# A change to a kernel

A Trainium2 kernel in Tile. Each change is traced through the code before it is run; then its result is given, and at the end why.

## The inputs

From the reference program:

~~~python
D_MODEL = 1024
BATCH = 1
SEQ = 2048
DEPTH = 2
DEC_BATCH = 1
DEC_SEQ = 32
PAST_LEN = 4096
CHUNK = 64
N_A_LAYERS = DEPTH // 2
N_B_LAYERS = DEPTH - N_A_LAYERS
A_HEADS = 8
A_DK = 128
A_DV = 128
A_QK = A_HEADS * A_DK
A_VW = A_HEADS * A_DV
CONV_W = 4
CONV_DIM = 2 * A_QK + A_VW
A_IN = CONV_DIM + A_VW + 2 * A_HEADS
B_Q_HEADS = 16
B_KV_HEADS = 4
B_GROUP = B_Q_HEADS // B_KV_HEADS
B_HD = 64
B_QW = B_Q_HEADS * B_HD
B_KVW = B_KV_HEADS * B_HD
B_IN = 2 * B_QW
WINDOW = 128
WINDOW_CHUNKS = WINDOW // CHUNK
ROPE_DIMS = B_HD // 4
ROPE_THETA = 500000.0
DN_ALPHA = (2 * DEPTH) ** 0.25
DN_BETA = (8 * DEPTH) ** -0.25
LN_EPS = 1e-5
RMS_EPS = 1e-6
kernel_name = 'yoco_gdn_swa_sink_stream_step'
_drawn_inputs = setup_inputs
def setup_inputs(seed: int = 0) -> dict:
    key = jax.random.key(seed)
    ks = jax.random.split(key, 24)
    def nrm(k, shape, scale):
        return jax.random.normal(k, shape, jnp.float32) * scale
    cache_rows = min(WINDOW, PAST_LEN)
    dt = jnp.exp(jax.random.uniform(ks[9], (N_A_LAYERS, A_HEADS), jnp.float32,
                                    minval=math.log(1e-3), maxval=math.log(1e-1)))
    return {
        'x_prompt': nrm(ks[0], (BATCH, SEQ, D_MODEL), 1.0),
        'x_sample': nrm(ks[1], (DEC_BATCH, DEC_SEQ, D_MODEL), 1.0),
        'state_delta': nrm(ks[2], (N_A_LAYERS, DEC_BATCH, A_HEADS, A_DK, A_DV), A_DK ** -0.5),
        'state_conv': nrm(ks[3], (N_A_LAYERS, DEC_BATCH, CONV_W - 1, CONV_DIM), 1.0),
        'cache_k': nrm(ks[4], (DEC_BATCH, cache_rows, B_KV_HEADS, B_HD), 1.0),
        'cache_v': nrm(ks[5], (DEC_BATCH, cache_rows, B_KV_HEADS, B_HD), 1.0),
        'a_w_in': nrm(ks[6], (N_A_LAYERS, D_MODEL, A_IN), D_MODEL ** -0.5),
        'a_conv_w': nrm(ks[7], (N_A_LAYERS, CONV_W, CONV_DIM), CONV_W ** -0.5),
        'a_log': jnp.log(jax.random.uniform(ks[8], (N_A_LAYERS, A_HEADS), jnp.float32, minval=1.0, maxval=16.0)),
        'a_dt_bias': dt + jnp.log(-jnp.expm1(-dt)),
        'a_norm_w': 1.0 + nrm(ks[10], (N_A_LAYERS, A_DV), 0.02),
        'a_w_out': nrm(ks[11], (N_A_LAYERS, A_VW, D_MODEL), (A_VW ** -0.5) * DN_BETA),
        'a_ln_g': 1.0 + nrm(ks[12], (N_A_LAYERS, D_MODEL), 0.02),
        'a_ln_b': nrm(ks[13], (N_A_LAYERS, D_MODEL), 0.02),
        'b_w_kv': nrm(ks[14], (D_MODEL, 2 * B_KVW), D_MODEL ** -0.5),
        'b_w_in': nrm(ks[15], (N_B_LAYERS, D_MODEL, B_IN), D_MODEL ** -0.5),
        'b_sinks': nrm(ks[16], (N_B_LAYERS, B_Q_HEADS), 0.5),
        'b_w_out': nrm(ks[17], (N_B_LAYERS, B_QW, D_MODEL), (B_QW ** -0.5) * DN_BETA),
        'b_ln_g': 1.0 + nrm(ks[18], (N_B_LAYERS, D_MODEL), 0.02),
        'b_ln_b': nrm(ks[19], (N_B_LAYERS, D_MODEL), 0.02),
    }
def setup_inputs(seed=0):
    import zlib
    import numpy as np
    out = dict(_drawn_inputs(seed))
    spreads = {}
    factors = {'a_norm_w': 8.0,
     'a_ln_g': 2.879,
     'a_ln_b': 2.677,
     'b_sinks': 64.0,
     'b_ln_g': 8.416,
     'b_ln_b': 8.252}
    for name, (base, spread) in spreads.items():
        noise = np.random.default_rng([zlib.crc32(name.encode()), seed]).standard_normal(out[name].shape)
        drawn = base * np.exp(spread * noise) if base else spread * noise
        out[name] = __import__('jax').numpy.asarray(drawn.astype(out[name].dtype))
    for name, factor in factors.items():
        out[name] = (out[name] * factor).astype(out[name].dtype)
    return out
~~~

## The kernel

This version passes the check below. Parts that the changes do not touch are left out, as marked.

~~~python
import itertools
import math
import types
from contextlib import ExitStack
import numpy as np
import concourse.bass as bass
import concourse.tile as tile
from concourse import mybir
F32 = mybir.dt.float32
F32R = mybir.dt.float32r
I32 = mybir.dt.int32
AF = mybir.ActivationFunctionType
# ... lines 13 to 75 left out
        self.tc, self.nc, self.I, self.O, self.T, self.G = tc, tc.nc, I, O, T, G
# ... lines 77 to 119 left out
        nc, I, T, G, big, one = self.nc, self.I, self.T, self.G, self.big, self.one
# ... lines 121 to 199 left out
        nc, I = self.nc, self.I
# ... lines 201 to 320 left out
    V = nc.vector
# ... lines 322 to 329 left out
    V.tensor_tensor(out=x, in0=abT[:, :, 0:8], in1=bcast(dtb), op=ALU.add)
    V.scalar_tensor_tensor(out=e, in0=x, scalar=-1.0, in1=x, op0=ALU.mult, op1=ALU.min)
    nc.scalar.activation(e, e, AF.Exp)
    V.tensor_scalar(out=s, in0=e, scalar1=2.0, scalar2=None, op0=ALU.add)
    V.reciprocal(out=s, in_=s)
    V.tensor_tensor(out=s, in0=s, in1=e, op=ALU.mult)
    V.tensor_tensor(out=w, in0=s, in1=s, op=ALU.mult)
    V.tensor_scalar(out=r, in0=w, scalar1=1.0 / 15.0, scalar2=None, op0=ALU.mult)
    for c in (13, 11, 9, 7, 5, 3):
        V.scalar_tensor_tensor(out=r, in0=r, scalar=1.0 / c, in1=w, op0=ALU.add, op1=ALU.mult)
    V.tensor_scalar(out=r, in0=r, scalar1=1.0, scalar2=2.0, op0=ALU.add, op1=ALU.mult)
    V.tensor_tensor(out=r, in0=r, in1=s, op=ALU.mult)
    V.scalar_tensor_tensor(out=r, in0=x, scalar=0.0, in1=r, op0=ALU.max, op1=ALU.add)
    V.scalar_tensor_tensor(out=r, in0=r, scalar=-1.0, in1=bcast(al), op0=ALU.mult, op1=ALU.mult)
    nc.gpsimd.memset(G["ekd"][:, NTT - 1, :], 0.0)
    nc.scalar.activation(w, abT[:, :, 8:16], AF.Exp, scale=-1.0)
    V.tensor_scalar(out=w, in0=w, scalar1=1.0, scalar2=None, op0=ALU.add)
    V.reciprocal(out=G["cc"], in_=w)
# ... lines 348 to 361 left out
    V.tensor_tensor(out=gl, in0=gl, in1=gc, op=ALU.subtract)
    nc.scalar.activation(G["ekd"][:, 0:NTT - 1, :], gl[:, 0:NTT - 1, :], AF.Exp)
    nc.scalar.activation(G["ekd"][:32, NTT - 1, :], gl[:32, NTT - 1, :], AF.Exp)
    V.tensor_scalar(out=G["ngc"][:], in0=gc, scalar1=-1.0, scalar2=None, op0=ALU.mult)
# ... lines 366 to 375 left out
    V = nc.vector
# ... lines 377 to 379 left out
    V.tensor_scalar(out=ei, in0=xi, scalar1=23, scalar2=None, op0=ALU.logical_shift_right)
    V.tensor_scalar(out=mi, in0=xi, scalar1=0x7FFFFF, scalar2=0x3F800000, op0=ALU.bitwise_and, op1=ALU.bitwise_or)
    V.tensor_copy(s[:], ei)
    V.tensor_scalar(out=e[:], in0=s[:], scalar1=-127.0, scalar2=math.log(2.0), op0=ALU.add, op1=ALU.mult)
    V.tensor_tensor(out=out, in0=out, in1=e[:], op=ALU.add)
    V.tensor_scalar(out=s[:], in0=m[:], scalar1=1.0, scalar2=None, op0=ALU.add)
    V.reciprocal(out=s[:], in_=s[:])
    V.scalar_tensor_tensor(out=s[:], in0=m[:], scalar=-1.0, in1=s[:], op0=ALU.add, op1=ALU.mult)
    V.tensor_tensor(out=m[:], in0=s[:], in1=s[:], op=ALU.mult)
    V.tensor_scalar(out=r[:], in0=m[:], scalar1=1.0 / 15.0, scalar2=None, op0=ALU.mult)
    for c in (13, 11, 9, 7, 5, 3):
        V.scalar_tensor_tensor(out=r[:], in0=r[:], scalar=1.0 / c, in1=m[:], op0=ALU.add, op1=ALU.mult)
    V.tensor_scalar(out=r[:], in0=r[:], scalar1=1.0, scalar2=2.0, op0=ALU.add, op1=ALU.mult)
    V.tensor_tensor(out=r[:], in0=r[:], in1=s[:], op=ALU.mult)
    V.tensor_tensor(out=out, in0=out, in1=r[:], op=ALU.add)
def norms(nc, G, parts, sel, kind, one, pt):
    V = nc.vector
# ... lines 397 to 403 left out
    V.tensor_scalar(out=x[:].rearrange("p (t h) -> p t h", h=H), in0=pv.rearrange("p h t -> p t h"),
                    scalar1=4e-6, scalar2=None, op0=ALU.add)
    xv = x[:].rearrange("p (t h) -> p t h", h=H)
    if kind == 0:
        V.tensor_scalar(out=G["eq"][:], in0=xv, scalar1=128.0 * RMS_EPS, scalar2=None, op0=ALU.mult)
# ... lines 409 to 411 left out
    V.scalar_tensor_tensor(out=G["hn"][:], in0=xv, scalar=0.5, in1=rv, op0=ALU.mult, op1=ALU.mult)
    V.reciprocal(out=x[:], in_=x[:])
    V.tensor_tensor(out=G["cc"], in0=G["cc"], in1=xv, op=ALU.mult)
    V.tensor_tensor(out=G["ekd"][:], in0=G["ekd"][:], in1=G["cc"], op=ALU.mult)
    add_log(nc, G["ngc"][:].rearrange("p t h -> p (t h)"), G["cc"].rearrange("p t h -> p (t h)"), one, 128, w)
def newton_steps(nc, pool, x, y, n, w, tag):
    V = nc.vector
    t = pool.tile([128, w], F32, tag=tag + "_t", name=tag + "_t")
    V.tensor_scalar(out=y[:n].bitcast(I32), in0=x[:n].bitcast(I32), scalar1=1, scalar2=None,
                    op0=ALU.logical_shift_right)
    yield
    V.tensor_scalar(out=y[:n].bitcast(I32), in0=y[:n].bitcast(I32), scalar1=-1, scalar2=0x5F3759DF,
                    op0=ALU.mult, op1=ALU.add)
    yield
    for _ in range(3):
        V.scalar_tensor_tensor(out=t[:n], in0=x[:n], scalar=-0.5, in1=y[:n], op0=ALU.mult, op1=ALU.mult)
        yield
        V.tensor_tensor(out=t[:n], in0=t[:n], in1=y[:n], op=ALU.mult)
        yield
        V.scalar_tensor_tensor(out=y[:n], in0=t[:n], scalar=1.5, in1=y[:n], op0=ALU.add, op1=ALU.mult)
        yield
def newton_column(nc, pool, x, y, n, tag):
    V = nc.vector
    t = pool.tile([128, 1], F32, tag=tag + "_t", name=tag + "_t")
    h = pool.tile([128, 1], F32, tag=tag + "_h", name=tag + "_h")
    V.tensor_scalar(out=y[:n].bitcast(I32), in0=x[:n].bitcast(I32), scalar1=1, scalar2=None,
                    op0=ALU.logical_shift_right)
    yield
    V.tensor_scalar(out=y[:n].bitcast(I32), in0=y[:n].bitcast(I32), scalar1=-1, scalar2=0x5F3759DF,
                    op0=ALU.mult, op1=ALU.add)
    yield
    V.tensor_scalar(out=h[:n], in0=x[:n], scalar1=-0.5, scalar2=None, op0=ALU.mult)
    yield
    for _ in range(3):
        V.tensor_scalar(out=t[:n], in0=h[:n], scalar1=y[:n, 0:1], scalar2=y[:n, 0:1], op0=ALU.mult, op1=ALU.mult)
        yield
        V.tensor_scalar(out=y[:n], in0=t[:n], scalar1=1.5, scalar2=y[:n, 0:1], op0=ALU.add, op1=ALU.mult)
# ... lines 449 to 456 left out
class LateGate:
# ... lines 458 to 499 left out
    def plan(self, order, first, whole):
        self.todo = [(name, m) for m in range(16)
                     for name in ("WH", "WL", "GA0", "GA1", "GA2", "GA3", "gth", "gz1", "gz2")]
        self.whole, self.shift = whole, whole - first - dict(order)["GA3"]
# ... lines 504 to 526 left out
"""
    def __init__(self, tc, es, I, O, T, G):
        self.nc, self.I, self.O, self.T, self.G = tc.nc, I, O, T, G
# ... lines 530 to 609 left out
    def turned(self, ch):
# ... lines 611 to 629 left out
    def late(self, ch, j):
# ... lines 631 to 713 left out
    def products(self, ch, pool, name, q, lhs, rhs, n):
# ... lines 715 to 717 left out
    def recall(self, ch, q):
        n, S = ch.n, ch.S[q]
        self.products(ch, self.pc, "ks", q, lambda j: ch.k[:, q * 4 + j, :n], lambda j: S[:, j, :], n)
# ... lines 721 to 723 left out
    def changes(self, ch, q):
        n = ch.n
        self.products(ch, self.pc, "vp", q, lambda j: self.u[:n, q * 4 + j, :n], lambda j: ch.vn[q][:n, j, :], n)
# ... lines 727 to 748 left out
    def gain(self, ch, q):
        n = ch.n
        self.products(ch, self.pc, "sp", q, lambda j: ch.kd[q][:n, j, :], lambda j: ch.vs[q][:n, j, :], 128)
# ... lines 752 to 787 left out
    def steps(self):
        D = Delta
        S = {"LE": lambda c: self.load(c, "E"), "Lgb": lambda c: self.load(c, "gb"), "Lk": lambda c: self.load(c, "k"),
             "NB": self.gather, "TT": self.unit, "L": self.turned, "SPR1": self.spread, "SPR2": self.spread_back,
# ... lines 792 to 797 left out
        for j in range(3):
            S[f"T{j + 1}"] = lambda c, j=j: self.late(c, j)
# ... lines 800 to 827 left out
    def run(self, chunks, S, gate, second, side, done):
        order = [(t[:t.index("+")], int(t[t.index("+") + 1:])) for t in self.ORDER.split()]
        steps, last = self.steps(), len(chunks) - 1
        for c, ch in enumerate(chunks):
            ch.split = self.SPLIT[c > self.OPEN]
            ch.S, ch.last = (self.S if ch.pool is None else S), ch.pool is not None or c == last
        gate.plan(order, self.FIRST + 2, self.WHOLE)
        gate.begin()
        for i in range(self.FIRST, last + 4):
# ... lines 837 to 841 left out
            for p, (name, off) in enumerate(order):
# ... lines 843 to 880 left out
class Ahead(Delta):
    BUFS = 1
    def __init__(self, tc, es, left, I, O, T, G):
        self.nc, self.I, self.O, self.T, self.G = tc.nc, I, O, T, G
# ... lines 885 to 890 left out
    def inverses(self, chunks):
# ... lines 892 to 901 left out
        for ch, tmp in zip(chunks, tmps):
# ... lines 903 to 913 left out
            self.turned(tmp)
# ... lines 915 to 956 left out
def add_products(nc, r, glo, ps, cs, n):
    V = nc.vector
    V.scalar_tensor_tensor(out=r[:n, cs], in0=r[:n, cs], scalar=ALPHA, in1=ps[:n], op0=ALU.mult, op1=ALU.add)
    if n <= 64:
        second = glo[:].bitcast(F32).rearrange("p k t -> p (k t)")[:n, cs]
        nc.scalar.copy(second, ps[n:2 * n])
        V.tensor_tensor(out=r[:n, cs], in0=r[:n, cs], in1=second, op=ALU.add)
class OutNorm:
# ... lines 965 to 994 left out
    def tile(self, parts, r, n):
        nc, V = self.nc, self.nc.vector
# ... lines 997 to 999 left out
        for c in range(2):
            cs = slice(c * 512, c * 512 + 512)
            ps = self.bank(c)
            for k in range(KC):
                out_products(nc, ps, ghi, glo, (w[0][:, k, cs], w[1][:, k, cs]), k, n)
                if k % 2 == 1:
                    yield (4 if n <= 64 else 6) * 0.227
            add_products(nc, r, glo, ps, cs, n)
            V.bn_stats(out=st[:n, c, :], in_=r[:n, cs])
        self.stats = st
    def scaled(self, r, n, st):
        nc, V = self.nc, self.nc.vector
        mv = self.two.tile([128, 2], F32, tag="mv", name="mv")
        V.bn_aggr(out=mv[:n], in_=st[:n])
        ve = self.two.tile([128, 1], F32, tag="ve", name="ve")
        V.tensor_scalar(out=ve[:n], in0=mv[:n, 1:2], scalar1=LN_EPS, scalar2=None, op0=ALU.add)
# ... lines 1016 to 1018 left out
        V.tensor_scalar(out=nb[:n], in0=mv[:n, 0:1], scalar1=rs[:n, 0:1], scalar2=-1.0, op0=ALU.mult, op1=ALU.mult)
        return lambda: nc.scalar.activation(r[:n], r[:n], AF.Identity, bias=nb[:n, 0:1], scale=rs[:n, 0:1])
    def affine(self, r, n, st):
        V, tabs = self.nc.vector, self.tabs
        V.tensor_tensor(out=r[:n], in0=r[:n], in1=tabs[0][:n], op=ALU.mult)
        V.tensor_tensor(out=r[:n], in0=r[:n], in1=tabs[1][:n], op=ALU.add)
class O1:
    def __init__(self, tc, es, I, O, T, G):
        self.nc, self.I, self.T, self.G = tc.nc, I, T, G
        self.on = OutNorm(tc, es, "o1", "left", I, "a", 2, T["wo"])
        self.steps, self.room = 0, None
    def fetch(self, c0, row, n):
        return self.on.fetch(self.T["g"][c0 // 128, :, :, :n], n)
    def rows(self, c0, row, n):
        return self.on.rows(self.I["x"][row:row + n, :], n)
    def affine(self, last, c0, row, n):
        self.on.affine(*last)
        self.nc.sync.dma_start(self.T["h"][row:row + n, :], last[0][:n])
    def turned(self, h, c0, row, n):
        hT = self.room().rearrange("p a b -> p (a b)")
        self.nc.vector.transpose(hT[:n], h[:n])
        rows = self.T["hT"].rearrange("h (c j) t -> j (h c) t", j=32)
        for a in range(0, n, 32):
            self.nc.sync.dma_start(rows[:, :, c0 + a:c0 + a + 32],
                                   hT[a:a + 32].rearrange("j (c i) -> j c i", i=32))
    def tiles(self, tiles, ready, more):
        on, last, parts, beside = self.on, None, [], ()
        for t in tiles[:2]:
            while not ready(t):
                yield 1.0
            g = self.fetch(*t)
            yield 0.0
            parts.append(on.low(g, on.cast(g, t[2]), t[2]))
        r = self.rows(*tiles[0])
        yield 0.0
        high, coming = None, ()
        for i, t in enumerate(tiles):
            beside = itertools.chain(beside, more(i))
            if i + 1 == len(tiles):
                yield from (out for out in beside if out)
            for j, out in enumerate(on.tile(parts.pop(0), r, t[2])):
                yield out
                next(beside, None)
                if j == 0 and last:
                    normalise = on.scaled(*last)
                elif j == 1:
                    if last:
                        normalise()
                    for c in coming:
                        parts.append(on.low(g, high, c[2]))
                    coming = tiles[i + 2:i + 3]
                    for c in coming:
                        while not ready(c):
                            yield 1.0
                        g = self.fetch(*c)
                elif j == 3 and last:
                    self.affine(last, *tiles[i - 1])
                elif j == 4 and last:
                    self.turned(last[0], *tiles[i - 1])
                if j == 6 and i + 1 < len(tiles):
                    following = self.rows(*tiles[i + 1])
            for c in coming:
                high = on.cast(g, c[2])
            last, r = (r, t[2], on.stats), following
        on.scaled(*last)()
        self.affine(last, *tiles[-1])
        self.turned(last[0], *tiles[-1])
        yield from more(len(tiles))
class P2:
    K, V, Q, Z = 0, 2, 4, 12
    FETCH, SUM, CAST, SUB, STEPS = 12, 5, 3, 2, 2
    EARLY, LATE = 4, 2
    HELD = 5
    PAIRS = (1, 2), (3, 4)
    RAWS, KEPT = 6, 3
    def __init__(self, tc, right, front, spare, I, O, T, G):
        self.tc, self.nc, self.I, self.O, self.T = tc, tc.nc, I, O, T
        self.ident = G["ident"]
        self.res0 = new_pool(tc, right, "p2_res0", 1, side="right")
        self.wk = new_pool(tc, right, "p2_wk", 11, side="right")
        self.ring = [new_pool(tc, right, "p2_wa", 1, side="right")]
        self.raws = [new_pool(tc, right, "p2_raw", 1, side="right")]
        self.ring.append(new_pool(tc, front, "p2_wb", 1, side="right"))
        self.raws.append(new_pool(tc, spare, "p2_raw2", 1, side="right"))
        self.wsums = new_pool(tc, spare, "p2_sums", 1, side="right")
# ... lines 1104 to 1110 stand in the diff
        self.px = new_pool(self.tc, left, "p2_px", 2, PSUM, side="left")
        self.pz = new_pool(self.tc, left, "p2_pz", 2, PSUM, side="left")
        self.py = new_pool(self.tc, left, "p2_py", 2, PSUM, side="left")
        self.load_tables()
    def out(self):
        return self.wk.tile([128, TB], F32, tag="o", name="o")
    def raw_act(self, src):
        t = self.wk.tile([128, TB], F32, tag="o", name="act_raw")
        self.nc.sync.dma_start(t[:], src)
        return t
    def load0(self, a):
        if a == 0:
            self.x0 = tuple(self.res0.tile([128, KC, TB], F32R, tag=t, name=t) for t in ("act_hi", "act_lo"))
        h, l = self.x0
        raws = [(k, self.raw_act(self.T["hT"][k, :, 0:TB])) for k in (a, a + 1)]
        for _ in range(4):
            yield
        for k, t in raws:
            self.nc.scalar.copy(h[:, k, :], t[:])
            self.rest(self.nc.gpsimd, l[:, k, :], t[:], h[:, k, :])
    @staticmethod
    def rest(P, lo, raw, hi):
        P.tensor_tensor(out=lo, in0=raw, in1=hi, op=ALU.subtract)
    def fetch(self, unit):
        for n, i in enumerate(unit.tiles):
            q = unit.slots[n]
            t = self.raws[q // self.KEPT > 0].tile([128, KC, 128], F32, tag=f"raw{q}", name="w_raw")
            self.nc.sync.dma_start(t[:], self.I["b_w"][i])
            unit.raws.append(t)
    def cast(self, p, j):
        pool = self.ring[j // self.EARLY]
        p.w = tuple(pool.tile([128, 4, 128], F32R, tag=f"{t}{j}", name=t) for t in ("w_hi", "w_lo"))
        (self.nc.gpsimd.tensor_copy if self.late else self.nc.scalar.copy)(p.w[0][:], p.src())
    ACTS = ("b11", "b21", "t2", "t1", "t3", "t4", "b22")
    def first_loads(self):
        self.begin(0, [self.raw_act] * 5)
    def first_pair(self, spare):
        self.acts = new_pool(self.tc, spare, "p2_act", self.HELD, side="right")
        for _ in range(self.HELD):
            self.bring(self.take_act)
    def operands(self):
        self.x = {n: tuple(self.res.tile([128, 4, TB], F32R, tag=n + t, name=n + t) for t in "hl") for n in self.ACTS}
    def take_act(self, src):
        t = self.acts.tile([128, TB], F32, tag="a", name="act_raw")
        self.nc.sync.dma_start(t[:], src)
        return t
    def presum(self, pair, load, pace, slices=range(4), hold=0):
        c, d = self.PAIRS[pair]
        P, T = self.nc.gpsimd, self.T
        for k in slices:
            b11, b12, b22, b21 = [load(T["hT"][i, :, b * TB:(b + 1) * TB])
                                  for i, b in ((k, c), (k, d), (4 + k, d), (4 + k, c))]
            for _ in range(pace):
                yield
            for j, (a, b, o) in enumerate(((b12, b11, b11), (b22, b12, b12), (b22, b11, b22), (b21, b22, b21))):
                P.tensor_tensor(out=o[:], in0=a[:], in1=b[:], op=ALU.subtract)
                for _ in range(pace // 2):
                    yield
            for _ in range(hold):
                yield
            for n, t in (("t1", b11), ("t3", b12), ("t2", b22), ("t4", b21)):
                self.nc.sync.dma_start(T["sums"][pair, int(n[1]) - 1, k], t[:])
                for _ in range(pace // 4):
                    yield
    def source(self, pair, name, k):
        c, d = self.PAIRS[pair]
        if name[0] == "t":
            return self.T["sums"][pair, int(name[1]) - 1, k]
        i, b = {"b11": (k, c), "b21": (4 + k, c), "b22": (4 + k, d)}[name]
        return self.T["hT"][i, :, b * TB:(b + 1) * TB]
    def begin(self, pair, loads):
        self.parts = [(pair, name, k) for name in self.ACTS for k in range(4)]
        self.coming = []
        for load in loads:
            self.bring(load)
    def bring(self, load):
        if self.parts:
            self.coming.append((self.load(*self.parts.pop(0), load), load))
    def load(self, pair, name, k, load):
        return load(self.source(pair, name, k))
# ... lines 1191 to 1208 left out
    def product(unit, n, src, rhs, ps, start, stop, after=None, sum=None, act=None):
# ... lines 1210 to 1225 left out
    def group(self, i, pair):
        c, d = self.PAIRS[pair]
        nc, V, P, f = self.nc, self.nc.vector, self.nc.gpsimd, self.scale(i)
# ... lines 1229 to 1259 left out
        def after7():
            copied("u3")
            self.delay(lambda: added("Z", "u3", i + 1, d), 1)
        def new(act, n, src, name, start, after=None, sum=None):
# ... lines 1264 to 1280 left out
    def plan(self, first, between, late, late_ps):
        def singles(tiles, ps):
            return [p for i in tiles for p in self.single(i, ps)]
        one, a = self.groups(0)
        two, b = self.groups(1)
        between = singles(between, self.ps)
        last = singles([self.Z + 1], self.ps)
        for n in a:
            self.then(a[n], self.operand(1, a[n].act[1]))
        early = [*singles(first, self.ps), *one, between[0], a["P4"], a["P3"], *between[1:], *two, last[0], b["P4"],
                 b["P3"], last[1]]
        late = singles(late, late_ps)
        self.main = self.stream(early + late, len(early) - 4)
        self.left = 2 * len(early)
# ... lines 1295 to 1303 left out
        p.after = after
# ... lines 1305 to 1310 left out
    def fetches(self, products, kept):
        used, when, uses = {}, {}, {}
        for j, p in enumerate(products):
# ... lines 1314 to 1316 left out
        for j, p in enumerate(products):
# ... lines 1318 to 1331 left out
    def stream(self, products, kept):
        n = len(products)
        self.have = set()
        when = self.fetches(products, kept)
        for p in range(-self.FETCH, n):
            for u in when.get(p, ()):
                self.fetch(u)
            if 0 <= p + self.SUM < n and products[p + self.SUM].sum:
                products[p + self.SUM].sum()
            if 0 <= p + self.CAST < n:
                self.cast(products[p + self.CAST], (p + self.CAST + self.EARLY - n) % self.slots)
            if 0 <= p + self.SUB < n:
                q = products[p + self.SUB]
                self.rest(self.sub, q.w[1][:], q.src(), q.w[0][:])
            if p < 0:
                yield 0.0
                continue
            if products[p].act:
                while products[p].act not in self.have:
                    next(self.side, None)
                next(self.beside, None)
            yield from self.multiply(products[p])
            if products[p].after:
                products[p].after()
            for _ in range(self.STEPS):
                next(self.side, None)
            self.settle(self.now)
            self.now += 1
            yield 1.13
    late = False
    now, later, side, beside = 0, (), iter(()), iter(())
    def settle(self, until):
        due, self.later = ([x for x in self.later if (x[0] <= until) == d] for d in (True, False))
        for _, f in sorted(due, key=lambda x: x[0]):
            f()
    def finish_all(self):
        while self.later:
            self.settle(self.now)
            self.now += 1
    def delay(self, f, n):
        self.later = [*self.later, (self.now + n, f)]
    def out_weights(self):
        nc, I, T, w = self.nc, self.I, self.T, D // 2
        for _ in range(8):
            yield
        for k in range(KC):
            for c in (slice(0, w), slice(w, D)):
                t = self.tab.tile([128, 2, w], F32R, tag="wo", name="wo_parts")
                raw = t[:, 1].bitcast(F32)
                nc.sync.dma_start(raw, I["b_w_out"][k][:, c])
                self.delay(lambda t=t, raw=raw: nc.scalar.copy(t[:, 0], raw), 2)
                self.delay(lambda t=t, raw=raw: self.rest(nc.gpsimd, t[:, 1], raw, t[:, 0]), 3)
                self.delay(lambda t=t, k=k, c=c: nc.sync.dma_start(
                    T["wob"][:, k, :, c].rearrange("a p d -> p a d"), t[:].bitcast(F32)), 5)
                for _ in range(8):
                    yield
    def multiply(self, p):
        nc, (hi, lo), (xh, xl) = self.nc, p.w, p.rhs()
        ps = p.ps()
        for k in range(4):
            nc.tensor.matmul(ps, hi[:, k, :], xh[:, k, :], start=p.start and k == 0, stop=False, skip_group_check=True)
            nc.tensor.matmul(ps, hi[:, k, :], xl[:, k, :], start=False, stop=False, skip_group_check=True)
            nc.tensor.matmul(ps, lo[:, k, :], xh[:, k, :], start=False, stop=p.stop and k == 3, skip_group_check=True)
            if k == 1:
                yield 1.13
    def scale(self, i):
        return 1.0 if i < self.Q else 0.125 if i < self.Z else 0.5
    def finish(self, c, i, b):
        nc, T, ts = self.nc, self.T, slice(b * TB, b * TB + TB)
        if i < self.V:
            turned = 64 if i == 0 else 0
            dst = T["bk"].rearrange("p (a s r) n -> s (p a) r n", a=2, s=4)
            self.regroup(c, i, ts, [dst[2 * i + s][:, :, ts] for s in range(2)], turned)
        elif i < self.Q:
            self.delay(lambda: self.turn(c, i - self.V, b), 2)
        elif i < self.Z:
            p, s = divmod(i - self.Q, 4)
            dst = T["bq"][p * 4:p * 4 + 4].rearrange("t (a s r) n -> s (t a) r n", a=2, s=4)[s][:, :, ts]
            self.regroup(c, i - 2, ts, [dst], 0 if s else 128)
        else:
            t = self.out()
            self.delay(lambda: nc.scalar.activation(t[:], c[:], AF.Tanh), 1)
            self.delay(lambda: nc.vector.scalar_tensor_tensor(out=c[:], in0=t[:], scalar=1.0, in1=c[:], op0=ALU.add,
                                                              op1=ALU.mult), 3 if self.late else 2)
            self.delay(lambda: nc.sync.dma_start(T["bz"][i - self.Z, :, ts], c[:]), 4 if self.late else 3)
    def regroup(self, c, j, ts, dst, turned):
        nc, row = self.nc, self.T["rows"][j]
        later = self.rope(c, turned) if turned else 1
        self.delay(lambda: nc.sync.dma_start(row[:, ts], c[:]), later)
        n = 128 // len(dst)
        for m, d in enumerate(dst):
            src = row[m * n:m * n + n, ts].rearrange("(g r) n -> g r n", r=16)
            self.delay(lambda d=d, src=src: nc.sync.dma_start(d, src), later + 5)
    def load_tables(self):
        if self.turned:
# ... lines 1427 to 1443 stand in the diff
        rows = self.T["bv"][b * TB:(b + 1) * TB, half * 128:half * 128 + 128]
        rows = rows.rearrange("(b i) (a j) -> a i b j", i=32, j=32)
        def store(a):
            s = slice(32 * a, 32 * a + 32)
            nc.sync.dma_start(rows[a], t[s].rearrange("i (b j) -> i b j", j=32))
        for a in range(4):
            self.delay(lambda a=a: store(a), 1 + a)
class Attention:
    EARLY = 4
    LATE = 5
    def __init__(self, tc, left, I, O, T, G):
        self.tc, self.nc, self.I, self.O, self.T, self.G = tc, tc.nc, I, O, T, G
        nc, V = tc.nc, tc.nc.vector
        L = "left"
        self.one = one = new_pool(tc, left, "t_one", 1, side=L)
        self.two = new_pool(tc, left, "t_two", 3, side=L)
        self.thr = new_pool(tc, left, "t_thr", 4, side=L)
        self.first = new_pool(tc, left, "t_wo", 1, side=L)
        self.ps_s = new_pool(tc, left, "t_ps", 1, PSUM, side=L)
        self.ps_t = new_pool(tc, left, "t_pt", 2, PSUM, side=L)
        self.ps_o = new_pool(tc, left, "t_po", 1, PSUM, side=L)
        self.kT = one.tile([128, 2, NP], F32, tag="kT", name="kT")
        self.vd = one.tile([128, 32, 2, 64], F32, tag="vd", name="vd")
        self.sinks = G["sinks"]
        self.S = [self.ps_s.tile([128, 2, 2, 256], F32, tag=f"S{p}", name="S") for p in range(2)]
        self.w = []
        self.held = {}
        self.pend = []
        self.data = {}
    def weights(self, pool, a, z):
        w = pool.tile([128, 2, z - a, D], F32R, tag="wo", name="wo")
        self.w += [w[:, :, k] for k in range(z - a)]
        for k in range(a, z):
            self.nc.sync.dma_start(w[:, :, k - a].bitcast(F32), self.T["wob"][:, k].rearrange("a p d -> p a d"))
            yield
    def early_weights(self):
        return self.weights(self.first, 0, self.EARLY)
    def middle_weights(self, left):
        return self.weights(new_pool(self.tc, left, "t_wo2", 1, side="left"), self.EARLY, self.LATE)
    def open_right(self, right):
        tc, I = self.tc, self.I
        R = "right"
        self.oone = new_pool(tc, right, "u_one", 1, side=R)
        self.otwo = new_pool(tc, right, "u_two", 2, side=R)
    def load_late(self):
        drain(self.weights(self.oone, self.LATE, KC))
        yield
        self.tabs = ln_tables(self.nc.sync, self.oone, self.I["b_ln_g"], self.I["b_ln_b"])
    def load_keys(self, a, z):
        self.nc.sync.dma_start(self.kT[:, :, a * 64:z * 64],
                               self.T["bk"][:, :, a * 64:z * 64].rearrange("a p t -> p a t"))
    def load_values(self, a, z):
        src = self.T["bv"][0:NP, :].rearrange("(c k) (h x) -> k c h x", k=64, h=2)
        for i in range(2):
            self.nc.sync.dma_start(self.vd[i * 64:i * 64 + 64, a:z].rearrange("k c p d -> k c (p d)"), src[:, a:z, i])
    turns = 0
    def next_bank(self):
        self.turns += 1
        return self.out_bank(self.turns % 2)
    def out_bank(self, i):
        return self.ps_o.tile([128, 512], F32, tag=("oa", "ob")[i], name="ot")
    def place_sinks(self, p, units, n, sinks):
        if self.held.get(p) != (n, sinks):
            self.held[p] = n, sinks
            src = self.sinks[:, sinks:sinks + 2 * units].rearrange("r (h u) t -> r h u t", h=2)
            self.nc.scalar.copy(self.S[p][:, :, :units, n - 1:n + 1], src)
    def open_softmax(self, S):
        x = types.SimpleNamespace(S=S, n=S.shape[3])
        x.e = self.thr.tile([128, 2, S.shape[2], 193], F32, tag="e", name="e", bufs=2)
        x.P = self.thr.tile([128, 2, 384], F32, tag="P", name="P", bufs=3)
        x.nm, x.sm = (self.thr.tile([128, 2, S.shape[2]], F32, tag=t, name=t)[:] for t in ("nm", "sm"))
        return x
    def largest(self, x):
        self.nc.vector.tensor_reduce(out=x.nm, in_=x.S, axis=AX.X, op=ALU.max, negate=True)
    def exps(self, x):
        for h in range(2):
            for u in range(x.S.shape[2]):
                self.nc.scalar.activation(x.e[:, h, u, :x.n], x.S[:, h, u, :], AF.Exp, bias=x.nm[:, h, u:u + 1],
                                          scale=1.0, accum_out=x.sm[:, h, u:u + 1])
    def inverse(self, x):
# ... lines 1524 to 1537 left out
        nc, V, pool = self.nc, self.nc.vector, self.otwo
# ... lines 1539 to 1551 left out
    def product(self, x, c, part):
        cs = slice(c * 512, c * 512 + 512)
        if part == 0:
            x.ps = self.out_bank(c)
        for k in range(part * KC // 2, (part + 1) * KC // 2):
            out_products(self.nc, x.ps, x.ghi, x.glo, (self.w[k][:, 0, cs], self.w[k][:, 1, cs]), k, x.n)
    def added(self, x, c):
        cs = slice(c * 512, c * 512 + 512)
        add_products(self.nc, x.r, x.glo, x.ps, cs, x.n)
    def stats(self, x, c):
        cs = slice(c * 512, c * 512 + 512)
        self.nc.vector.bn_stats(out=x.st[:x.n, c, :], in_=x.r[:x.n, cs])
# ... lines 1564 to 1585 left out
    def tail(self, x):
# ... lines 1587 to 1592 left out
        for c, r, cs in rows:
            nc.scalar.activation(r, r, AF.Identity, bias=nm[:n, 0:1], scale=1.0)
            nc.gpsimd.tensor_tensor(out=r, in0=r, in1=tabs[0][:n, cs], op=ALU.mult)
        drain(steps)
        for c, r, cs in rows:
            V.scalar_tensor_tensor(out=r, in0=r, scalar=x.rs[:n, 0:1], in1=tabs[1][:n, cs], op0=ALU.mult, op1=ALU.add)
            (nc.sync, nc.scalar)[c].dma_start(self.O["y"][x.t0:x.t0 + n, cs], r)
# ... lines 1600 to 1632 left out
    def sampled_copies(self, pt, trs):
        for half, tr in enumerate(trs):
# ... lines 1635 to 1679 left out
    def turned(self, n, P):
# ... lines 1681 to 1718 left out
    def run(self, gates, opened):
# ... lines 1720 to 1746 left out
        def turn(i, p):
            x = P.pop((i, p))
            pts[i, p] = self.turned(order[i], x) if i < last else self.sampled_turned(x)
# ... lines 1750 to 1891 left out
    def rest(self):
        self.give(1e9)
def program(tc, I, O, T, G):
    nc = tc.nc
    left, right, mid = ExitStack(), ExitStack(), ExitStack()
    p1 = P1(tc, left, right, mid, I, O, T, G)
    p1.qkv()
    z = p1.z((0, 1, 2), p1.ps, nc.gpsimd, p1.w24)
    with tc.manual_schedule(engines={ET.PE, ET.DVE}):
        for a, b in ((2, 5), (2, 4), (1, 4)):
            for _ in range(a):
                next(p1.tail)
            for _ in range(b):
                next(z)
        drain(p1.tail)
    nc.sync.dma_start(O["conv"][:, :, :], p1.convo[:])
    mid.close()
    zp = new_pool(tc, left, "p1_z", 2, side="left")
    p1.room = zp, ("zth", "z")
    chunks = [Chunk(NP, NS)] + [Chunk(t * 128, 128) for t in range(16)]
    chunks[0].pool = zp
    ahead = Ahead(tc, mid, left, I, O, T, G).inverses(chunks[:2])
    next(ahead)
    p1.parts = new_pool(tc, mid, "p1_wo", 2, side="right"), "wo_parts"
    with tc.manual_schedule(engines={ET.PE, ET.DVE}):
        for _ in range(18):
            next(z)
        for i, _ in enumerate(ahead):
            if i < 8 or i % 2:
                next(z, None)
            if i % 16 == 8:
                next(p1.wo, None)
        drain(z)
        drain(p1.wo)
    w = p1.first_gate(nc.gpsimd)
    raw = p1.late_raw(zp, 1)
    mid.close()
    right.close()
    delta = Delta(tc, right, I, O, T, G)
    S = delta.sampled(zp)
    sent = set()
    o1 = []
    def side(o):
        if o is None:
            left.close()
            o1.append(O1(tc, left, I, O, T, G))
            o1[0].room = lambda: delta.four.tile([128, KC, 128], F32, tag="k", name="hT", bufs=Delta.BUFS)[:]
        else:
            next(o1[0].on.rest, None)
            if o1[0].steps == 16:
                o1[0].on.tabs = o1[0].on.tables()
            o1[0].steps += 1
    def outputs():
        tiles = [(t * 128, t * 128, min(128, NT - t * 128)) for t in range(NTT)]
        yield from o1[0].tiles(tiles, lambda t: t[0] in sent, more)
    def more(i):
        if 3 <= i < 6:
            for _ in range(4):
                next(p2[0].main)
                yield
        elif 6 <= i < 10:
            yield from p2[0].load0(2 * i - 12)
        elif 11 <= i < 15:
            yield from p2[0].presum(0, p2[0].raw_act, 2, (i - 11,), 3)
        elif i == 16:
            p2[0].first_loads()
            yield from p2[0].go(4)
        elif i == 17:
            yield from p2[0].go(8)
    p2 = []
    second = Filler(outputs())
    def done(ch):
        sent.add(ch.t0)
    with tc.manual_schedule(engines={ET.PE, ET.DVE, ET.Activation}):
        delta.run(chunks, S, LateGate(p1, zp, w, raw), second, side, done)
    right.close()
    front, spare = ExitStack(), ExitStack()
    p2.append(P2(tc, right, front, spare, I, O, T, G))
    last = ExitStack()
    hp = new_pool(tc, last, "o1_hT", 2, side="right")
# ... lines 1972 to 1978 stand in the diff
    p2 = p2[0]
    with tc.manual_schedule(engines={ET.PE, ET.DVE, ET.Activation, ET.Pool, ET.SP}):
        p2.first_pair(spare)
        left.close()
        p2.open_left(left)
        p2.sub = nc.vector
        p2.operands()
        p2.build()
        p2.beside = p2.out_weights()
        drain(p2.go(p2.left))
        p2.finish_all()
        p2.late = True
    left.close()
    spare.close()
    att = Attention(tc, left, I, O, T, G)
    later.append(att)
    def gates():
        for m in range(14):
            next(p2.main)
            next(p2.main)
            if m == 4:
                att.load_keys(12, 32)
                att.load_values(12, 32)
                early = att.early_weights()
            elif m == 6:
                next(early)
            elif m == 8:
                drain(early)
            elif m == 10:
                front.close()
                drain(att.middle_weights(left))
            yield
        drain(p2.main)
        p2.finish_all()
        yield
    def opened():
        right.close()
        att.open_right(right)
        late_weights = att.load_late()
        next(late_weights)
        first = att.finish(*att.pend.pop(0))
        drain(late_weights)
        att.load_keys(0, 6)
        att.load_values(0, 6)
        return first
    with tc.manual_schedule(engines={ET.PE, ET.DVE, ET.Activation, ET.Pool, ET.SP}):
        att.load_keys(6, 12)
        att.start(8)
        att.load_values(6, 12)
        att.start(10)
        att.gate(8)
        att.gate(10)
        att.run(gates(), opened)
    left.close()
    right.close()
def make_consts(tc, I, pool):
    nc = tc.nc
    G = {}
    G["ident"] = pool.tile([128, 128], F32, tag="ident", name="ident")
    nc.sync.dma_start(G["ident"][:], I["ident"])
    raw = pool.tile([128, 12], F32, tag="sinks", name="sinks")
    for i in range(2):
        nc.sync.dma_start(raw[i * 64:i * 64 + 64, 0:8], I["sinks"][i].partition_broadcast(64))
    for i in range(4):
        nc.sync.dma_start(raw[i * 32:i * 32 + 32, 8:12], I["sinks_s"][i].partition_broadcast(32))
    G["sinks"] = pool.tile([128, 12, 2], F32, tag="twice", name="twice")
    nc.vector.tensor_copy(G["sinks"][:], raw[:].unsqueeze(2).to_broadcast([128, 12, 2]))
    for name in ("hn", "eq", "ekd", "egl", "ngc"):
        G[name] = pool.tile([128, NTT, H], F32, tag=name, name="t_" + name)
    return G
OUT_SHAPES = {
    "conv": (128, 24, 6),
    "p_delta": (8, 128, 128),
    "s_delta": (8, 128, 128),
    "k_last": (2, 128, 160),
    "s_kT": (2, 128, 128),
    "s_v": (128, 256),
    "v_last": (128, 256),
    "y": (NT, D),
}
def heads(a):
    return np.asarray(a).reshape(-1, 2, 2, 64).transpose(0, 2, 1, 3).reshape(-1, 256)
def host_inputs(inp):
# ... lines 2062 to 2100 left out
    cos, sin = np.cos(ang), np.sin(ang)
    both = np.stack([np.tile(np.concatenate([cos, cos]), (8, 1)), np.tile(np.concatenate([-sin, sin]), (8, 1))], 1)
    out["cs"] = c(both.reshape(128, 2, NB, TB).transpose(2, 0, 1, 3))
# ... lines 2104 to 2172 left out
~~~

## The check

Each version is built for the chip and then run in the instruction-level simulator with its race detector on. The run must end, and the outputs must be finite and agree with the reference within bounds. A version can fail by a data race, a semaphore race, a deadlock, NaN or inf, wrong values, a read of memory that it has not written, or a refusal by the build. The simulator fills memory that was never written with NaN and refuses most reads of bytes that still belong to an earlier tile. Tile gives a tile its slot at its first write; tiles of one tag take their slots in the order in which the code first writes them, while other ready work may be reordered; a deadlock over slots is found when the kernel is built. The race detector takes semaphore waits and drains, with what follows from them, as order. Queue order serves between TensorE's matmuls and transposes, except in the row-tile case below; on another engine it does not order a compute instruction's write after an earlier compute instruction's read, whatever the distance. It also counts as data races, when nothing orders them, two engines on one PSUM bank and 32-partition quadrant, reads included; two matmuls from different row tiles of one tiling mode into one bank and quadrant; and two Pool instructions in which different Q7 cores both read or both write the same 16 partitions, the cores being counted from each operand's start partition. A wait on an engine's compute instruction covers its earlier compute instructions. Most reads of SBUF or PSUM bytes last written under another tensor's name are refused, padding included.

## Change 1, to the kernel above

~~~diff
--- before.py
+++ after.py
@@ -1104,7 +1104,7 @@
         self.ppr = new_pool(tc, spare, "p2_psr", 2, PSUM, side="right")
         self.slots = self.EARLY + self.LATE
         self.sub = self.nc.gpsimd
-        self.turned = [1, 2] * 3 + [0] * 3 + [3, 4] * 3
+        self.turned = [1, 2] * 3 + [3, 4] * 3
     def open_left(self, left):
         self.res = new_pool(self.tc, left, "p2_res", 1, side="left")
         self.tab = new_pool(self.tc, left, "p2_tab", 1, side="left")
@@ -1427,17 +1427,24 @@
             self.cs = self.tab.tile([128, 2, TB], F32, tag="cs", name="cs")
             self.nc.sync.dma_start(self.cs[:], self.I["cs"][self.turned.pop(0)])
     def rope(self, a, n):
-        nc, V, cs = self.nc, self.nc.vector, self.cs
+        nc, V, late = self.nc, self.nc.vector, int(self.late)
         s = self.out()
+        if late:
+            cos, sin = self.out(), self.out()
+            for j, t in enumerate((cos, sin)):
+                nc.sync.dma_start(t[:n], self.I["cs"][0, :n, j])
+        else:
+            cos, sin = self.cs[:, 0], self.cs[:, 1]
         mask = [(i + 8) % 16 + i // 16 * 16 for i in range(32)]
         def products():
             V.stream_shuffle(s[:n], a[:n], mask)
-            nc.gpsimd.tensor_tensor(out=s[:n], in0=s[:n], in1=cs[:n, 1, :], op=ALU.mult)
-            V.tensor_tensor(out=a[:n], in0=a[:n], in1=cs[:n, 0, :], op=ALU.mult)
-            self.load_tables()
-        self.delay(products, 1)
-        self.delay(lambda: V.tensor_tensor(out=a[:n], in0=a[:n], in1=s[:n], op=ALU.add), 2)
-        return 3
+            nc.gpsimd.tensor_tensor(out=s[:n], in0=s[:n], in1=sin[:n], op=ALU.mult)
+            V.tensor_tensor(out=a[:n], in0=a[:n], in1=cos[:n], op=ALU.mult)
+            if not late:
+                self.load_tables()
+        self.delay(products, 1 + late)
+        self.delay(lambda: V.tensor_tensor(out=a[:n], in0=a[:n], in1=s[:n], op=ALU.add), 2 + late)
+        return 3 + late
     def turn(self, c, half, b):
         nc, t = self.nc, self.out()
         nc.vector.transpose(t[:], c[:])
@@ -1972,7 +1979,7 @@
     o1[0].room = lambda: hp.tile([128, KC, 128], F32, tag="hT", name="hT")[:]
     o1[0].on.spare = p2[0].ps
     later = []
-    p2[0].plan((5, 6, 7, 9, 10, 11, 1), (0, 2, 3, 4, 8), (12, *range(14, 20)), lambda: later[0].next_bank())
+    p2[0].plan((5, 6, 7, 9, 10, 11, 1), range(14, 19), (0, 4, 8, 2, 3, 12, 19), lambda: later[0].next_bank())
     with tc.manual_schedule(engines={ET.PE, ET.DVE, ET.Activation, ET.SP}):
         second.rest()
     last.close()
~~~

### Trace

1. The diff, hunk by hunk.
   - `self.turned` loses its three `0` entries. This is the list of blocks of `I["cs"]` loaded into the single tile `cs` of pool `p2_tab`.
   - `rope` gains a late form. It takes two more tiles of tag `o` (pool `p2_wk`, 11 slots), fills them by sync DMA from `I["cs"][0, :n, j]`, and shifts its delays by one.
   - `plan` swaps output tiles. `between` goes from (0, 2, 3, 4, 8) to 14..18, and `late` goes from (12, 14..19) to (0, 4, 8, 2, 3, 12, 19). This changes when the DRAM tensors `bk`, `bv`, `bq`, `bz` and `rows` are written for the block the singles serve.

2. Which tiles exist, and are all still computed? Before: 7 first + 5 between + tile 13 + 7 late = 20. After: 5, 6, 7, 9, 10, 11, 1; 14..18; 13; 0, 4, 8, 2, 3, 12, 19. That is again 20 with no repeats. `late` still has 7 tiles, and `gates` makes 14 trips of two `next(p2.main)`. `stream` gives two yields per product, one inside `multiply` at `k == 1` and one at the end, so that is 14 products, or two per late tile. The count holds.

3. Which block do the singles serve? `PAIRS = (1, 2), (3, 4)` serve blocks 1 to 4, and `load0` loads `hT[k, :, 0:TB]`, block 0. With 2080 rows (2048 + 32) and five blocks, TB is 416. The new late form reads `I["cs"][0, ...]`, which agrees. Block 0 therefore covers tokens 0 to 415.

4. Does the table list still match its uses? `finish` calls `rope` where `turned` is nonzero: tile 0 with 64, and tiles 4 and 8 (s = 0) with 128. That is three tiles per block. The first list, 5, 6, 7, 9, 10, 11, 1, has none. The groups use 1 and 2 three times and then 3 and 4 three times, 12 entries. Tiles 14..18 have none. The first load in `open_left` pops block 1, and each early rope pops the next entry; `if self.turned:` guards the end. The removed zeros matched block 0's three ropes, which are now late, so this closes.

5. Is the late rope itself sound? `self.cs` lives in a left pool closed before attention opens, and the late branch does not touch it. `cos` and `sin` are [128, 416] fp32 SBUF tiles; for n = 64 the DMA fills `t[:64]`, and the products read `cos[:64]` and `sin[:64]`. `stream_shuffle` writes `s[:n]` before the Pool multiply reads it. The Pool operands are all SBUF, as the Trainium skill requires of GpSimd in its PSUM page. Each DMA writes its tile under its own name before the reads are issued, and semaphores come from the framework. The late sequence is products at 2, addition at 3 and row DMA at 4, so `return 3 + late` follows the addition.

6. Could the `o` slots run out? One rope holds `c`, `s`, `cos` and `sin`. The row DMA comes at 4 and the regrouping DMAs, which read DRAM only, at 9. A new tile finishes every two products, so at most a few tiles overlap: about 4 per rope for tiles 0, 4 and 8, with `c` released after step 4. Roughly 8 to 10 of 11 are live at once, and a reused slot waits on reads already issued in program order. No added bytes arise. The pool `p2_wk` is on the right, closed only in `opened`. No fault shows here.

7. Who reads what tile 0 writes? Tile 0 of block 0 goes through `regroup(c, i, ts, [dst[2 * i + s][:, :, ts] ...])` into `T["bk"]`, columns 0 to 415. Tiles 2 and 3 go through `turn` into `T["bv"][b * TB:(b + 1) * TB, ...]`, rows 0 to 415. Before the change all three sat in `between`, so `drain(p2.go(p2.left))` and `p2.finish_all()` had issued these writes before `Attention` was built. `self.left = 2 * len(early)` covers only the early list. They are now in `late`, run by `gates`.

8. Where are the first reads? The last schedule block opens with `att.load_keys(6, 12)`, before `att.run(gates(), opened)`. It reads `T["bk"][:, :, a * 64:z * 64]`, columns 384 to 767. Columns 384 to 415 belong to block 0. Does another writer supply them? Tile 1 (first list) supplies only its own index values, `dst[2]` and `dst[3]`; tile 0 supplies `dst[0]` and `dst[1]`. The group products write from column 416. So 32 columns of the part that tile 0 supplies have no earlier writer.

9. Could tile 0 have been issued by then? `late_ps` calls `later[0].next_bank()`, and `later` is filled by `later.append(att)` just before. The 4-product lookahead in `stream` only fetches and casts; `multiply` and `after` run in `gates`. Tile 0 ends on trip m = 1, and its regrouping DMA comes 9 products later, around m = 10. The load is earlier in program order, so dependency tracking makes the write wait for the read, never the reverse.

10. Values next. `att.load_values(6, 12)` also precedes `gates` and reads from row 384. Rows 384 to 415 come from tiles 2 and 3, now fourth and fifth in `late`. The same hole appears.

11. Are the bytes used? `att.start(8)` has a 192-key window (`193` columns with the sink), chunks 6 to 8, so chunk 6 begins at token 384. The other loads do not repair it: `load_keys(12, 32)` at m == 4 starts at column 768, and `load_keys(0, 6)` ends at 383. Chunk 6 is read once only.

12. The other moved tiles: queries 4 and 8 of block 0 serve chunks below 6.5, while `start(8)` and `start(10)` use tokens 512 onward in block 1. Later consumers of block 0 lie in left-out lines; the verdict does not need them. Gate tiles 14..18 are written earlier than before, which is harmless.

13. Weighing. The rope rewrite and the table list close. The reordering is certain to fail on every schedule: the `load_keys(6, 12)` DMA takes DRAM bytes that nothing has written. No race arises, since the later write is ordered behind the read. The forecast is a read of never-written memory; if the simulator let the DMA through, the fill would surface as NaN in the scores of `start(8)`.

Verdict before the run: it reads memory that it has not written, or goes out of bounds (chance of passing: 4 in 100).

### Result

The version produced NaN or inf.

~~~text
NonfiniteError: s_bk_75 has 4096 nan elements, 4.166666666666666%
~~~

## Trying a fix

Step 8 found this fault, and step 10 its twin in `bv`. The load by `load_keys(6, 12)` has 128 * 2 * 384 = 98304 elements; tile 0's half in 32 columns is 128 * 32 = 4096, the message's 4.17%. Tiles 0, 2, 3 must precede it.

~~~diff
--- before.py
+++ after.py
@@ -1105,5 +1105,5 @@
         self.slots = self.EARLY + self.LATE
         self.sub = self.nc.gpsimd
-        self.turned = [1, 2] * 3 + [3, 4] * 3
+        self.turned = [1, 2] * 3 + [0] + [3, 4] * 3
     def open_left(self, left):
         self.res = new_pool(self.tc, left, "p2_res", 1, side="left")
@@ -1980,5 +1980,5 @@
     o1[0].on.spare = p2[0].ps
     later = []
-    p2[0].plan((5, 6, 7, 9, 10, 11, 1), range(14, 19), (0, 4, 8, 2, 3, 12, 19), lambda: later[0].next_bank())
+    p2[0].plan((5, 6, 7, 9, 10, 11, 1), (0, 2, 3, 14, 15), (4, 8, 12, *range(16, 20)), lambda: later[0].next_bank())
     with tc.manual_schedule(engines={ET.PE, ET.DVE, ET.Activation, ET.SP}):
         second.rest()
~~~

Tiles 0, 2 and 3 return to their old early positions, so block 0's keys and values are issued before attention loads them. Both lists keep five and seven tiles; 13 table entries match one initial load and 13 early ropes, the last of which loads none. Queries 4 and 8 stay late with the new rope. The remaining risk is a left-out read of block 0's queries before `gates` ends, unlikely because keys 0 to 5 arrive only in `opened`. Chance of passing: 80 in 100.

The patched version passed the check.

The run confirms on the simulator, not on a chip, that the patch cures the fault, with table list and tile order changed together and neither tested alone. Only tile 0 has to precede `load_keys(6, 12)`; tiles 2 and 3 write `bv` and have to precede `att.load_values(6, 12)`. It gives up the late move of tiles 0, 2 and 3 and the early move of 16, 17 and 18; the late rope stays for tiles 4 and 8. That no read of block 0's queries comes too early was a guess at left-out lines, which the pass bears out here.

## Why change 1 failed

The deciding rule comes from the code and the simulator's fill: a load must follow, in program order, the write that fills its source. Before the change, tiles 0, 2 and 3 stood in `between`, so `drain(p2.go(p2.left))` and `p2.finish_all()` had issued their writes before `Attention` was built. Dependency tracking cannot help once the write stands after the read. A chip would be harmed too: the code itself loads bytes that the kernel has not yet written as part of the keys of chunk 6, and no later printed load replaces them.

The trace in hindsight. The forecast was right about the cause, but it expected first a refusal of the read; the report was NaN found in `bk`, not in "the scores of `start(8)`", which step 13 gave as the fallback. Steps 7 and 8 decided it. Step 9 is false in "The 4-product lookahead": the code has `FETCH` 12, `SUM` 5, `CAST` 3 and `SUB` 2, and it subtracts as well as fetching and casting. Step 10's second hole, tiles 2 and 3 in `T["bv"]`, has no message of its own; the patched version has both tiles back in `between`. TB = 416 was inferred, and step 6's "Roughly 8 to 10 of 11" was a guess. The patched version runs the late rope only for tiles 4 and 8, so step 5's form passed the simulator with n = 128; with n = 64 no passing run has tried it; step 11 leaned on left-out lines.

To carry over. When output tiles are moved from an early list to a late one, list every load issued before the moved tile's own delayed store, loads issued while the late list runs included, and check its row or column range against the block boundaries, since here a range starting at 384 reached 32 columns into block 0.
